# A change to a kernel

A Trainium2 kernel in Tile. Each change is traced through the code before it is run; then its result is given, and at the end why.

## The inputs

From the reference program:

~~~python
D_MODEL = 1024
BATCH = 1
SEQ = 512
DEPTH = 1
LRU_WIDTH = D_MODEL // 4
LRU_BLOCKS = 4
LRU_BLOCK_W = LRU_WIDTH // LRU_BLOCKS
LRU_CONV = 4
LRU_C = 8.0
GLA_HEADS = 4
GLA_DV = (D_MODEL // 4) // GLA_HEADS
GLA_DK = GLA_DV // 2
GLA_GATE_RANK = 16
GLA_TAU = 16.0
GLA_CHUNK = 64
MOBA_HEADS = 8
MOBA_DH = (D_MODEL // 2) // MOBA_HEADS
MOBA_BLOCK = 256
MOBA_TOPK = 3
MOBA_Q_CHUNK = 128
REL_BUCKETS = 32
REL_MAX_DIST = 128
D_FF = -(-8 * D_MODEL // (3 * 256)) * 256
GLA_QK_W = GLA_HEADS * GLA_DK
GLA_V_W = GLA_HEADS * GLA_DV
MOBA_W = MOBA_HEADS * MOBA_DH
D_MIX = LRU_WIDTH + GLA_V_W + MOBA_W
IN_SPLITS = (LRU_WIDTH, LRU_WIDTH, GLA_QK_W, GLA_QK_W, GLA_V_W, GLA_GATE_RANK, GLA_V_W, MOBA_W, MOBA_W, MOBA_W)
D_IN = sum(IN_SPLITS)
RMS_EPS = 1e-6
NEG_INF = -1e30
kernel_name = "hymba_rglru_gla_moba_sandwich"
_drawn_inputs = setup_inputs
def setup_inputs(seed: int = 0) -> dict:
    key = jax.random.key(seed)
    ks = jax.random.split(key, 24)
    f32 = jnp.float32
    L = DEPTH
    def nrm(k, shape, scale):
        return jax.random.normal(k, shape, f32) * scale
    u = jax.random.uniform(ks[12], (L, LRU_WIDTH), f32, 0.9, 0.999) ** (1.0 / LRU_C)
    return {
        'x': nrm(ks[0], (BATCH, SEQ, D_MODEL), 1.0),
        'pre_mix_norm': 1.0 + nrm(ks[1], (L, D_MODEL), 0.02),
        'post_mix_norm': 1.0 + nrm(ks[2], (L, D_MODEL), 0.02),
        'pre_ffn_norm': 1.0 + nrm(ks[3], (L, D_MODEL), 0.02),
        'post_ffn_norm': 1.0 + nrm(ks[4], (L, D_MODEL), 0.02),
        'w_in': nrm(ks[5], (L, D_MODEL, D_IN), D_MODEL ** -0.5),
        'w_out': nrm(ks[6], (L, D_MIX, D_MODEL), D_MIX ** -0.5),
        'lru_conv_w': nrm(ks[7], (L, LRU_CONV, LRU_WIDTH), LRU_CONV ** -0.5),
        'lru_conv_b': nrm(ks[8], (L, LRU_WIDTH), 0.01),
        'lru_wa': nrm(ks[9], (L, LRU_BLOCKS, LRU_BLOCK_W, LRU_BLOCK_W), LRU_BLOCK_W ** -0.5),
        'lru_ba': nrm(ks[10], (L, LRU_WIDTH), 0.01),
        'lru_wx': nrm(ks[11], (L, LRU_BLOCKS, LRU_BLOCK_W, LRU_BLOCK_W), LRU_BLOCK_W ** -0.5),
        'lru_bx': nrm(ks[13], (L, LRU_WIDTH), 0.01),
        'lru_lambda': jnp.log(u) - jnp.log1p(-u),
        'gla_gate_w2': nrm(ks[14], (L, GLA_GATE_RANK, GLA_QK_W), GLA_GATE_RANK ** -0.5),
        'gla_gate_b': nrm(ks[15], (L, GLA_QK_W), 0.01),
        'gla_norm': 1.0 + nrm(ks[16], (L, GLA_V_W), 0.02),
        'rel_bias': nrm(ks[17], (REL_BUCKETS, MOBA_HEADS), 0.2),
        'w_ffn_gate': nrm(ks[18], (L, D_MODEL, D_FF), D_MODEL ** -0.5),
        'w_ffn_up': nrm(ks[19], (L, D_MODEL, D_FF), D_MODEL ** -0.5),
        'w_ffn_down': nrm(ks[20], (L, D_FF, D_MODEL), D_FF ** -0.5),
    }
def setup_inputs(seed=0):
    import zlib
    import numpy as np
    out = dict(_drawn_inputs(seed))
    spreads = {}
    factors = {'post_mix_norm': 3.405,
     'pre_ffn_norm': 3.634,
     'post_ffn_norm': 17.602,
     'lru_ba': 64.0,
     'lru_bx': 64.0,
     'gla_gate_b': 8.0,
     'gla_norm': 4.248,
     'lru_conv_b': 4.052,
     'rel_bias': 3.23}
    for name, (base, spread) in spreads.items():
        noise = np.random.default_rng([zlib.crc32(name.encode()), seed]).standard_normal(out[name].shape)
        drawn = base * np.exp(spread * noise) if base else spread * noise
        out[name] = __import__('jax').numpy.asarray(drawn.astype(out[name].dtype))
    for name, factor in factors.items():
        out[name] = (out[name] * factor).astype(out[name].dtype)
    return out
~~~

## The kernel

This version passes the check below.

~~~python
from contextlib import ExitStack
import numpy as np
import concourse.bass as bass
import concourse.tile as tile
from concourse import mybir
from concourse._compat import with_exitstack
from concourse.masks import make_identity
F32 = mybir.dt.float32
F32R = mybir.dt.float32r
AF = mybir.ActivationFunctionType
ALU = mybir.AluOpType
AX = mybir.AxisListType
PSUM = bass.MemoryType.PSUM
DRAM = bass.MemoryType.DRAM
S = 512
D = 1024
DC = D // 128
NT = S // 128
DFF = 2816
NF = DFF // 128
EPS = 1e-6
NEG = -1e30
HEADS = 8
BUCKETS = 32
REL_MAX = 128
ZW = 383
WARM = (19, 0)
LRU_D = 8.7
LRU_E = 1.6
GLA_D = 3.9
GLA_0 = 1.0
LATE_LO = True
LOADS = (1, 2, 2, 4)
START = "S0 R0 C00 C01 T01 D0 B1 R1 T00 H00 W1 L00 C11 C10 M00 H01 T11 L01 S2 T10 R2 H10 L10 H11 M01 M10 L11 M11 C20 T20 C21 W2 B3 T21 H20 R3 L20 M02 H21 M12 M20 C30 T30 H30 C31 L21 M21 M22 L30 T31 M30 H31 L31 M31 M32"
Z_D = 11.2
QK_D = 0.0
ENG = {mybir.EngineType.PE}
FINE_ATT = True
FINE_LRU = True
SM_D = 2.9
NEXT_D = 0.3
PT_D = 2.1
PT_0 = 3.2
KV_A = 4.2
KV_B = 0.0
ON_D = 1.8
GLR_D = 3.9
KET_D = 5.3
LRU_S = 2.9
LRU_0 = 4.3
QB = 1
QKB = 2
SPR_D = 0.3
def bucket_starts():
    n = np.arange(S)
    nf = np.maximum(n, 1).astype(np.float32)
    half = BUCKETS // 2
    large = half + (np.log(nf / np.float32(half)) / np.float32(np.log(REL_MAX / half))
                    * np.float32(BUCKETS - half)).astype(np.int32)
    b = np.where(n < half, n, np.minimum(large, BUCKETS - 1))
    return [int(np.searchsorted(b, i)) for i in range(BUCKETS)] + [S]
class Weave:
    def __init__(self):
        self.now = 0.0
        self.side = []
    def add(self, gen, delay=0.0):
        self.side.append([self.now + delay, gen, None])
    def run(self):
        for item in list(self.side):
            while item[0] <= self.now and (item[2] is None or item[2]()):
                item[2] = None
                step = next(item[1], None)
                if step is None:
                    self.side.remove(item)
                    break
                if callable(step):
                    item[2] = step
                    continue
                self.now += step[0]
                item[0] = self.now + step[1]
                break
    def main(self, dur, fn):
        fn()
        self.now += dur
        self.run()
    def drain(self, idle=0.3):
        while self.side:
            self.now += idle
            self.run()
@with_exitstack
def tile_hybrid_layer(ctx: ExitStack, tc: tile.TileContext,
                      x, pre_mix_norm, post_mix_norm, pre_ffn_norm, post_ffn_norm, w_in, w_out,
                      conv_w, conv_b, wa, ba, wx, bx, lam, gate_w2, gate_b, gla_norm, rel_bias,
                      w_gate, w_up, w_down, out):
    nc = tc.nc
    V = nc.vector
    pool = lambda **k: ctx.enter_context(tc.tile_pool(**k))
    const = pool(name="const", bufs=1)
    wraw = pool(name="wraw", bufs=4)
    whl = pool(name="whl", bufs=4)
    small = pool(name="small", bufs=8)
    psum = pool(name="psum", bufs=4, space=PSUM)
    dram = pool(name="dram", bufs=1, space=DRAM)
    W = Weave()
    w_in, w_out, w_gate, w_up, w_down = (w[0] for w in (w_in, w_out, w_gate, w_up, w_down))
    def bank(tag):
        return psum.tile([128, 512], F32, name=tag, tag=tag)
    def split_psum(ph, hi, lo, scale=None):
        if scale is None:
            nc.scalar.activation(hi, ph, AF.Copy)
            V.tensor_tensor(out=lo, in0=ph, in1=hi.bitcast(F32), op=ALU.subtract)
        else:
            nc.scalar.activation(hi, ph, AF.Copy, scale=scale)
            V.scalar_tensor_tensor(out=lo, in0=ph, scalar=scale, in1=hi.bitcast(F32),
                                   op0=ALU.mult, op1=ALU.subtract)
    def split_sbuf(t, hi, lo, eng=None):
        nc.scalar.activation(hi, t, AF.Copy)
        (eng or V).tensor_tensor(out=lo, in0=t, in1=hi.bitcast(F32), op=ALU.subtract)
    def col_chunk(w, c0, nch, col, width):
        return w[c0 * 128:(c0 + nch) * 128, col:col + width].rearrange("(c p) n -> p c n", p=128)
    chunks = []
    def add(key, src, late=False):
        chunks.append((key, src, late))
    def add_cols(key, w, col, width=256, cuts=(4, 4)):
        c0 = 0
        for i, n in enumerate(cuts):
            add((key, i), col_chunk(w, c0, n, col, width))
            c0 += n
    GV_CUTS = (3, 3, 2)
    MV_CUTS = (2, 2, 2, 2)
    add_cols("gv", w_in, 768, 272, GV_CUTS)
    add_cols("lru_x", w_in, 0)
    add_cols("gqk", w_in, 512)
    add_cols("mq0", w_in, 1296)
    add_cols("mk0", w_in, 1808)
    add_cols("mv", w_in, 2320, 512, MV_CUTS)
    add_cols("mq1", w_in, 1552)
    add_cols("mk1", w_in, 2064)
    add_cols("lru_g", w_in, 256)
    add_cols("g_out", w_in, 1040)
    KORD = [4, 5, 0, 1, 2, 3, 6, 7]
    for i, k in enumerate(KORD):
        add(("wo", k), w_out[k * 128:(k + 1) * 128, :], i >= 4)
    for f in range(0, NF, 2):
        add_cols(("gate", f), w_gate, f * 128)
        add_cols(("up", f), w_up, f * 128)
    for f in range(NF):
        add(("down", f), w_down[f * 128:(f + 1) * 128, :])
    where = {c[0]: i for i, c in enumerate(chunks)}
    ready = {}
    state = dict(fine=True, load=0, split=0, ahead=0)
    late = {}
    def pump_load(n):
        while state["load"] < min(n, len(chunks)):
            key, src, _ = chunks[state["load"]]
            t = wraw.tile([128, 1024], F32, name="wraw")
            if len(src.shape) == 3:
                w = src.shape[1] * src.shape[2]
                dst = t[:, :w].rearrange("p (c n) -> p c n", c=src.shape[1])
            else:
                w = src.shape[1]
                dst = t[:, :w]
            nc.sync.dma_start(dst, src)
            ready[key] = (t, w, src.shape)
            state["load"] += 1
    def pump_split(n, eng=None):
        while state["split"] < min(n, len(chunks)):
            key, src, lt = chunks[state["split"]]
            if lt and "pool" not in late:
                break
            pump_load(state["split"] + 1)
            t, w, shp = ready[key]
            p = late["pool"] if lt else whl
            hi = p.tile([128, 1024], F32R, name="whi")
            lo = p.tile([128, 1024], F32R, name="wlo")
            for c in (slice(0, w // 2), slice(w // 2, w)) if state["fine"] else (slice(0, w),):
                split_sbuf(t[:, c], hi[:, c], lo[:, c], eng)
            if len(shp) == 3:
                hi, lo = (q[:, :w].rearrange("p (c n) -> p c n", c=shp[1]) for q in (hi, lo))
            ready[key] = (hi, lo)
            state["split"] += 1
    def get(key, ahead=None):
        i = where[key]
        ahead = state["ahead"] if ahead is None else ahead
        pump_split(i + 1)
        pump_load(i + 5)
        pump_split(i + 1 + ahead)
        return ready[key]
    mixp = tc.alloc_tile_pool(name="mixp", bufs=1, side="left")
    mixH = mixp.tile([128, 8, S], F32R, name="mixH")
    mixL = mixp.tile([128, 8, S], F32R, name="mixL")
    htp = tc.alloc_tile_pool(name="htp", bufs=1, side="left")
    hH = htp.tile([128, DC, S], F32R, name="hH")
    hL = htp.tile([128, DC, S], F32R, name="hL")
    sp = tc.alloc_tile_pool(name="startp", bufs=2, side="right")
    def rstd_of(ss, n, width):
        v = small.tile([128, 16], F32, name="rs")
        V.tensor_scalar(out=v[:, :n], in0=ss, scalar1=1.0 / width, scalar2=EPS, op0=ALU.mult, op1=ALU.add)
        o = small.tile([128, 16], F32, name="rstd")
        nc.gpsimd.tensor_tensor(out=o[:, :n], in0=v[:, :n], in1=mhalf[:, :n], op=ALU.pow)
        return o
    def square(t, pl, cs=slice(0, D)):
        junk = pl.tile([128, D], F32, name="nh")
        ss = small.tile([128, 1], F32, name="ss")
        nc.scalar.activation(junk[:, cs], xt[t][:, cs], AF.Square, accum_out=ss)
        return ss
    def transpose_half(t, h, dst_hi, dst_lo, half):
        p = bank("at")
        for c in range(4):
            cc = half * 4 + c
            nc.tensor.transpose(p[:, c * 128:(c + 1) * 128], h[:, cc * 128:(cc + 1) * 128], ident)
        pv = p.rearrange("p (c n) -> p c n", c=4)
        sl = (slice(None), slice(half * 4, half * 4 + 4), slice(t * 128, (t + 1) * 128))
        split_psum(pv, dst_hi[sl], dst_lo[sl])
    def post_norm(pl, po, xtile, g, dst=None):
        ss = small.tile([128, 2], F32, name="ss2")
        rs = small.tile([128, 2], F32, name="rs2")
        y = []
        for half in range(2):
            cs = slice(half * 512, (half + 1) * 512)
            junk = pl.tile([128, 512], F32, name="pj")
            nc.scalar.activation(junk, po[half], AF.Square, accum_out=ss[:, half:half + 1])
            if half == 0:
                V.tensor_scalar(out=ss[:, 0:1], in0=ss[:, 0:1], scalar1=EPS * D, scalar2=None, op0=ALU.add)
            else:
                V.tensor_scalar(out=rs[:, 0:1], in0=ss[:, 1:2], scalar1=ss[:, 0:1], scalar2=1.0 / D,
                                op0=ALU.add, op1=ALU.mult)
                nc.gpsimd.tensor_tensor(out=rs[:, 1:2], in0=rs[:, 0:1], in1=mhalf[:, :1], op=ALU.pow)
            yy = pl.tile([128, 512], F32, name="py")
            V.tensor_tensor(out=yy, in0=po[half], in1=g[:, cs], op=ALU.mult)
            y.append(yy)
        for half in range(2):
            cs = slice(half * 512, (half + 1) * 512)
            V.scalar_tensor_tensor(out=xtile[:, cs], in0=y[half], scalar=rs[:, 1:2], in1=xtile[:, cs],
                                   op0=ALU.mult, op1=ALU.add)
            if dst is not None:
                nc.sync.dma_start(dst[:, cs], xtile[:, cs])
    def mm3(ps, lh, ll, rh, rl, start, stop):
        nc.tensor.matmul(ps, lhsT=lh, rhs=rh, start=start, stop=False)
        nc.tensor.matmul(ps, lhsT=lh, rhs=rl, start=False, stop=False)
        nc.tensor.matmul(ps, lhsT=ll, rhs=rh, start=False, stop=stop)
    def unit_fm(ps, key, rh, rl, i, j, c, tok=slice(0, S)):
        hi, lo = get((key, i))
        cs = slice(j * 128, (j + 1) * 128)
        cc = 4 * i + c
        mm3(ps[j][:, tok], hi[:, c, cs], lo[:, c, cs], rh[:, cc, tok], rl[:, cc, tok], cc == 0, cc == DC - 1)
    def part_fm(ps, key, rh, rl, i, tok=slice(0, S), js=(0, 1)):
        for j in js:
            for c in range(4):
                W.main(0.645 * (tok.stop - tok.start) / S, lambda: unit_fm(ps, key, rh, rl, i, j, c, tok))
    def proj_fm(key):
        ps = [bank("mm") for _ in range(2)]
        for i in range(2):
            part_fm(ps, key, hH, hL, i)
        return ps
    def part_tm(o, key, width, cuts, t, i, late_lo=False):
        ts = slice(t * 128, (t + 1) * 128)
        c0 = sum(cuts[:i])
        def one(c, k):
            hi, lo = get((key, i))
            cc = c0 + c
            lhs, rhs = ((hH, hi), (hH, lo), (hL, hi))[k]
            nc.tensor.matmul(o, lhsT=lhs[:, cc, ts], rhs=rhs[:, c, :], start=cc == 0 and k == 0,
                             stop=cc == DC - 1 and k == 2)
        if late_lo:
            for k in range(3):
                for c in range(cuts[i]):
                    W.main(0.215 * width / S, lambda: one(c, k))
        else:
            for c in range(cuts[i]):
                def unit():
                    for k in range(3):
                        one(c, k)
                W.main(0.645 * width / S, unit)
    def proj_tm(key, width, cuts):
        ps = [bank("mm") for _ in range(NT)]
        for i in range(len(cuts)):
            for t in range(NT):
                part_tm(ps[t][:, :width], key, width, cuts, t, i)
        return ps
    HALVES = (slice(0, S // 2), slice(S // 2, S))
    xt = [sp.tile([128, D], F32, name=f"x{t}", bufs=1) for t in range(NT)]
    gsb = sp.tile([128, D], F32, name="gsb", bufs=1)
    for t, n in enumerate(LOADS):
        nc.sync.dma_start(xt[t], x[0, t * 128:(t + 1) * 128])
        if t == 0:
            nc.sync.dma_start(gsb, pre_mix_norm.broadcast_to([128, D]))
        pump_load(n)
    ident = const.tile([128, 128], F32)
    make_identity(nc, ident)
    mhalf = const.tile([128, 16], F32)
    nc.gpsimd.memset(mhalf, -0.5)
    NV = 19
    vcol = const.tile([128, NV], F32)
    vecs = {}
    def vec(name, j):
        c = vecs[name] + j
        return vcol[:, c:c + 1]
    pe_order = ctx.enter_context(tc.manual_schedule(engines=ENG))
    with tc.manual_schedule():
        wm = bank("mm")
        for i in range(WARM[0]):
            nc.tensor.transpose(wm[:, :128], ident, ident)
        for i in range(WARM[1]):
            nc.tensor.transpose(wm[:, :128], ident, ident)
        h = [sp.tile([128, D], F32, name=f"h{t}", bufs=1) for t in range(NT)]
        sums, rstd, tp, gv = {}, {}, {}, [bank("mm") for _ in range(NT)]
        def sq_act(t):
            sums[t] = square(t, sp)
        def sq_dve(t):
            junk = sp.tile([128, D], F32, name="nh")
            sums[t] = small.tile([128, 1], F32, name="ss")
            V.tensor_tensor_reduce(out=junk, in0=xt[t], in1=xt[t], op0=ALU.mult, op1=ALU.add,
                                   scale=1.0, scalar=0.0, accum_out=sums[t])
        def sq_both(t):
            a = square(t, sp, slice(0, D // 2))
            junk = sp.tile([128, D], F32, name="nh")
            b = small.tile([128, 1], F32, name="ss")
            cs = slice(D // 2, D)
            V.tensor_tensor_reduce(out=junk[:, cs], in0=xt[t][:, cs], in1=xt[t][:, cs], op0=ALU.mult, op1=ALU.add,
                                   scale=1.0, scalar=EPS * D, accum_out=b)
            sums[t] = (a, b)
        def rs(t):
            if isinstance(sums[t], tuple):
                a, b = sums[t]
                v = small.tile([128, 1], F32, name="ss")
                V.tensor_scalar(out=v, in0=a, scalar1=b, scalar2=1.0 / D, op0=ALU.add, op1=ALU.mult)
                rstd[t] = small.tile([128, 16], F32, name="rstd")
                nc.gpsimd.tensor_tensor(out=rstd[t][:, :1], in0=v, in1=mhalf[:, :1], op=ALU.pow)
            else:
                rstd[t] = rstd_of(sums[t], 1, D)
        def scale(t, half):
            cs = slice(half * 512, (half + 1) * 512)
            V.scalar_tensor_tensor(out=h[t][:, cs], in0=xt[t][:, cs], scalar=rstd[t][:, 0:1], in1=gsb[:, cs],
                                   op0=ALU.mult, op1=ALU.mult)
        def flip(t, half):
            p = tp[t, half] = bank("at")
            for c in range(4):
                cc = half * 4 + c
                nc.tensor.transpose(p[:, c * 128:(c + 1) * 128], h[t][:, cc * 128:(cc + 1) * 128], ident)
        def part(t, half):
            sl = (slice(None), slice(half * 4, half * 4 + 4), slice(t * 128, (t + 1) * 128))
            return tp[t, half].rearrange("p (c n) -> p c n", c=4), hH[sl], hL[sl]
        def hi(t, half):
            p, a, b = part(t, half)
            nc.scalar.activation(a, p, AF.Copy)
        def lo(t, half):
            p, a, b = part(t, half)
            V.tensor_tensor(out=b, in0=p, in1=a.bitcast(F32), op=ALU.subtract)
        def wsplit(i, eng):
            pump_split(i + 1, eng)
        def mm(t, i):
            part_tm(gv[t][:, :272], "gv", 272, GV_CUTS, t, i, LATE_LO)
        ops = dict(B=sq_both, S=sq_act, Q=sq_dve, R=rs, C=scale, T=flip, H=hi, L=lo, M=mm,
                   W=lambda i: wsplit(i, nc.gpsimd), D=lambda i: wsplit(i, V))
        for step in START.split():
            ops[step[0]](*(int(c) for c in step[1:]))
        state["ahead"] = 2
        state["fine"] = FINE_LRU
    sp.release()
    qkp = tc.alloc_tile_pool(name="qkp", bufs=1, side="right")
    vrow = const.tile([NV, 128], F32)
    r = 0
    for name, src, n in (("conv_w", conv_w, 8), ("conv_b", conv_b, 2), ("ba", ba, 2), ("bx", bx, 2),
                         ("lam", lam, 2), ("gate_b", gate_b, 1), ("gla_norm", gla_norm, 2)):
        if name == "conv_w":
            src = src[0].rearrange("w (a b) -> (w a) b", b=128)
        else:
            src = src.rearrange("o (a b) -> (o a) b", b=128)
        nc.sync.dma_start(vrow[r:r + n, :], src)
        vecs[name] = r
        r += n
    bdw = {}
    for nm, w in (("wa", wa), ("wx", wx)):
        t = htp.tile([128, 2, 128], F32, name=f"bd_{nm}")
        V.memset(t, 0.0)
        for half in range(2):
            nc.sync.dma_start(t[half * 64:(half + 1) * 64, :, half * 64:(half + 1) * 64],
                                w[0].rearrange("(j e) i o -> e i j o", e=2)[half])
        bdw[nm] = t
    gw2 = htp.tile([16, 128], F32, name="gw2")
    nc.sync.dma_start(gw2, gate_w2[0])
    pv = bank("at")
    nc.tensor.transpose(pv[:, :NV], vrow, ident[:NV, :NV])
    V.tensor_copy(vcol, pv[:, :NV])
    gp = tc.alloc_tile_pool(name="gp", bufs=1, side="right")
    def tg(shape=(128, S)):
        t = gp.tile([128, S + 3], F32, name="g", tag="g", bufs=12)
        if len(shape) == 3:
            return t[:, :shape[1] * shape[2]].rearrange("p (a b) -> p a b", a=shape[1])
        return t[:shape[0], :shape[1]]
    lamv = vcol[:, vecs["lam"]:vecs["lam"] + 2]
    sc = htp.tile([128, 16], F32, name="sc")
    e, z, z2, acc, m, w8, w4 = (sc[:, 2 * i:2 * i + 2] for i in range(7))
    lru_h = []
    vtok = gp.tile([128, NT, 256], F32, name="vtok")
    glr = gp.tile([128, NT, 16], F32, name="glr")
    rmask = htp.tile([128, 8, 64], F32, name="rmask")
    amask = htp.tile([128, 128], F32, name="amask")
    def softplus_lam():
        V.tensor_scalar(out=z, in0=lamv, scalar1=-1.0, scalar2=None, op0=ALU.mult)
        V.tensor_scalar(out=m, in0=z, scalar1=0.0, scalar2=None, op0=ALU.max)
        V.tensor_tensor(out=z, in0=lamv, in1=z, op=ALU.max)
        nc.scalar.activation(e, z, AF.Exp, scale=-1.0)
        V.tensor_scalar(out=z, in0=e, scalar1=2.0, scalar2=None, op0=ALU.add)
        V.reciprocal(z, z)
        V.tensor_tensor(out=z, in0=z, in1=e, op=ALU.mult)
        V.tensor_tensor(out=z2, in0=z, in1=z, op=ALU.mult)
        V.tensor_scalar(out=acc, in0=z2, scalar1=1.0 / 15, scalar2=1.0 / 13, op0=ALU.mult, op1=ALU.add)
        for d in (11, 9, 7, 5, 3, 1):
            V.tensor_tensor(out=acc, in0=acc, in1=z2, op=ALU.mult)
            V.tensor_scalar(out=acc, in0=acc, scalar1=1.0 / d, scalar2=None, op0=ALU.add)
        V.tensor_tensor(out=acc, in0=acc, in1=z, op=ALU.mult)
        V.scalar_tensor_tensor(out=m, in0=acc, scalar=2.0, in1=m, op0=ALU.mult, op1=ALU.add)
        V.tensor_scalar(out=w8, in0=m, scalar1=-8.0, scalar2=None, op0=ALU.mult)
        V.tensor_scalar(out=w4, in0=m, scalar1=4.0, scalar2=None, op0=ALU.mult)
    def lru_gen(ps):
        xcs, rs, us, las, lts = [], [], [], [], []
        for j in range(2):
            xp = tg((128, S + 3))
            V.memset(xp[:, 0:3], 0.0)
            nc.scalar.activation(xp[:, 3:], ps[j], AF.Copy)
            xc = tg()
            V.tensor_scalar(out=xc, in0=xp[:, 0:S], scalar1=vec("conv_w", j), scalar2=vec("conv_b", j),
                            op0=ALU.mult, op1=ALU.add)
            for w in range(1, 4):
                V.scalar_tensor_tensor(out=xc, in0=xp[:, w:w + S], scalar=vec("conv_w", 2 * w + j), in1=xc,
                                       op0=ALU.mult, op1=ALU.add)
            xcs.append(xc)
        softplus_lam()
        yield 0.0, LRU_D
        for j in range(2):
            pr, pi = bank("at"), bank("at")
            nc.tensor.matmul(pr, lhsT=bdw["wa"][:, j, :], rhs=xcs[j], start=True, stop=True)
            nc.tensor.matmul(pi, lhsT=bdw["wx"][:, j, :], rhs=xcs[j], start=True, stop=True)
            rr, u = tg(), tg()
            nc.scalar.activation(rr, pr, AF.Sigmoid, bias=vec("ba", j))
            nc.scalar.activation(u, pi, AF.Sigmoid, bias=vec("bx", j))
            V.tensor_tensor(out=u, in0=u, in1=xcs[j], op=ALU.mult)
            rs.append(rr)
            us.append(u)
            yield 1.71, LRU_S
        yield 0.0, LRU_E
        for j in range(2):
            a, tt = tg(), tg()
            nc.scalar.activation(a, rs[j], AF.Exp, scale=w8[:, j:j + 1])
            nc.scalar.activation(tt, rs[j], AF.Tanh, scale=w4[:, j:j + 1])
            las.append(a)
            lts.append(tt)
        for j in range(2):
            nc.scalar.activation(lts[j], lts[j], AF.Sqrt)
        for j in range(2):
            mult = tg()
            V.scalar_tensor_tensor(out=mult, in0=las[j], scalar=1.0, in1=lts[j], op0=ALU.add, op1=ALU.mult)
            V.memset(mult[:, 0:1], 1.0)
            V.tensor_tensor(out=us[j], in0=us[j], in1=mult, op=ALU.mult)
            hh = mixp.tile([128, S], F32, name=f"lruh{j}")
            V.tensor_tensor_scan(out=hh, data0=las[j], data1=us[j], initial=0.0, op0=ALU.mult, op1=ALU.add)
            lru_h.append(hh)
    got = {}
    ygla = []
    def gla_gen():
        pgl = bank("at")
        for t in range(NT):
            nc.tensor.transpose(pgl[:16, t * 128:(t + 1) * 128], glr[:, t, :], ident)
        glrT = tg((16, S))
        V.tensor_copy(glrT, pgl[:16, :])
        yield 0.43, GLR_D
        pz = bank("at")
        nc.tensor.matmul(pz, lhsT=gw2, rhs=glrT, start=True, stop=True)
        ga, gm, cum, e1 = tg(), tg(), tg(), tg()
        nc.scalar.activation(ga, pz, AF.Abs, bias=vec("gate_b", 0))
        V.tensor_scalar(out=gm, in0=pz, scalar1=vec("gate_b", 0), scalar2=0.0, op0=ALU.add, op1=ALU.min)
        nc.scalar.activation(ga, ga, AF.Exp, scale=-1.0)
        nc.scalar.activation(ga, ga, AF.Ln, bias=1.0)
        V.tensor_tensor(out=gm, in0=gm, in1=ga, op=ALU.subtract)
        V.tensor_tensor_scan(out=cum, data0=rmask.rearrange("p a b -> p (a b)"), data1=gm, initial=0.0,
                             op0=ALU.mult, op1=ALU.add)
        e2, e3 = tg(), tg()
        nc.scalar.activation(e1, cum, AF.Exp, scale=1.0 / 16)
        nc.scalar.activation(e2, cum, AF.Exp, scale=-1.0 / 16)
        cum3 = cum.rearrange("p (a b) -> p a b", b=64)
        V.tensor_tensor(out=e3.rearrange("p (a b) -> p a b", b=64),
                        in0=cum3[:, :, 63:64].to_broadcast([128, 8, 64]), in1=cum3, op=ALU.subtract)
        nc.scalar.activation(e3, e3, AF.Exp, scale=1.0 / 16)
        yield 0.86, Z_D
        yield lambda: "gqk" in got
        ps = got["gqk"]
        qd, kd, ke = tg(), tg(), tg()
        V.tensor_tensor(out=ke, in0=ps[1], in1=e3, op=ALU.mult)
        V.scalar_tensor_tensor(out=qd, in0=ps[0], scalar=32.0 ** -0.5, in1=e1, op0=ALU.mult, op1=ALU.mult)
        V.tensor_tensor(out=kd, in0=ps[1], in1=e2, op=ALU.mult)
        qdz = gp.tile([128, NT, 4, 128], F32, name="qdz")
        nc.gpsimd.memset(qdz, 0.0)
        for h in range(4):
            hs = slice(32 * h, 32 * h + 32)
            nc.scalar.activation(qdz[hs, :, h, :], qd[hs].rearrange("p (t n) -> p t n", t=NT), AF.Copy)
        yield 0.0, GLA_D
        pk = bank("at")
        for t in range(NT):
            nc.tensor.transpose(pk[:, t * 128:(t + 1) * 128], ke[:, t * 128:(t + 1) * 128], ident)
        ket = tg((128, NT, 128))
        nc.scalar.activation(ket.rearrange("p a b -> p (a b)"), pk, AF.Copy)
        stt = gp.tile([128, 8, 256], F32, name="stt")
        nc.gpsimd.memset(stt[:, 1:, :], 0.0)
        yield 0.43, KET_D
        def kv(c):
            t, cc = divmod(c, 2)
            pkv = bank("at")
            cs = slice(64 * cc, 64 * cc + 64)
            nc.tensor.matmul(pkv[:, :256], lhsT=ket[cs, t, :], rhs=vtok[cs, t, :], start=True, stop=True)
            for h in range(4):
                hs, vs = slice(32 * h, 32 * h + 32), slice(64 * h, 64 * h + 64)
                if c == 0:
                    V.tensor_copy(stt[hs, 1, vs], pkv[hs, vs])
                else:
                    V.scalar_tensor_tensor(out=stt[hs, c + 1, vs], in0=stt[hs, c, vs],
                                           scalar=e1[hs, 64 * c + 63:64 * c + 64], in1=pkv[hs, vs],
                                           op0=ALU.mult, op1=ALU.add)
        on = gp.tile([128, NT, 256], F32, name="on")
        for t in range(NT):
            pa = bank("at")
            ts = slice(t * 128, (t + 1) * 128)
            nc.tensor.matmul(pa, lhsT=kd[:, ts], rhs=qdz[:, t].rearrange("p a b -> p (a b)"),
                             start=True, stop=True)
            at = tg((128, 4, 128))
            V.tensor_tensor(out=at, in0=pa.rearrange("p (a b) -> p a b", a=4),
                            in1=amask[:, None, :].to_broadcast([128, 4, 128]), op=ALU.mult)
            kv(2 * t)
            yield 1.3, KV_A
            if 2 * t + 1 < 7:
                kv(2 * t + 1)
            po = bank("at")
            for h in range(4):
                vs = slice(64 * h, 64 * h + 64)
                nc.tensor.matmul(po[:, vs], lhsT=at[:, h, :], rhs=vtok[:, t, vs], start=h == 0, stop=False,
                                 skip_group_check=True)
            for cc in range(2):
                c = 2 * t + cc
                if c:
                    cs = slice(64 * cc, 64 * cc + 64)
                    nc.tensor.matmul(po[cs, :256], lhsT=qd[:, 64 * c:64 * c + 64], rhs=stt[:, c, :],
                                     start=False, stop=True, skip_group_check=True)
            sq = gp.tile([128, 256], F32, name="sq", bufs=2)
            nc.scalar.activation(sq, po[:, :256], AF.Square)
            ss = small.tile([128, 4], F32, name="ss4")
            V.tensor_reduce(out=ss, in_=sq.rearrange("p (a b) -> p a b", a=4), axis=AX.X, op=ALU.add)
            rstd = rstd_of(ss, 4, 64)
            V.tensor_tensor(out=on[:, t].rearrange("p (a b) -> p a b", a=4),
                            in0=po[:, :256].rearrange("p (a b) -> p a b", a=4),
                            in1=rstd[:, :4, None].to_broadcast([128, 4, 64]), op=ALU.mult)
            yield 2.2, KV_B
        yield 0.0, ON_D
        for j in range(2):
            p = bank("at")
            for t in range(NT):
                nc.tensor.transpose(p[:, t * 128:(t + 1) * 128], on[:, t, j * 128:(j + 1) * 128], ident)
            y = mixp.tile([128, S], F32, name=f"ygla{j}")
            nc.scalar.activation(y, p, AF.Copy, scale=vec("gla_norm", j))
            ygla.append(y)
            yield 0.43, 0.2
    nc.gpsimd.memset(rmask, 1.0)
    nc.gpsimd.memset(rmask[:, :, 0:1], 0.0)
    nc.gpsimd.memset(amask, 1.0)
    nc.gpsimd.affine_select(out=amask, in_=amask, pattern=[[1, 128]], compare_op=ALU.is_ge, fill=0.0,
                            base=0, channel_multiplier=-1)
    nc.gpsimd.memset(amask[0:64, 64:128], 0.0)
    starts = bucket_starts()
    relT = htp.tile([HEADS, BUCKETS], F32, name="relT")
    nc.sync.dma_start(relT, rel_bias.rearrange("b h -> h b"))
    rel31 = htp.tile([128, HEADS], F32, name="rel31")
    nc.sync.dma_start(rel31, rel_bias[BUCKETS - 1:BUCKETS, :].broadcast_to([128, HEADS]))
    for t in (relT, rel31):
        nc.gpsimd.tensor_scalar(out=t, in0=t, scalar1=-1.0, scalar2=None, op0=ALU.mult)
    brev = htp.tile([HEADS, ZW], F32, name="brev")
    nc.gpsimd.memset(brev[:, 256:ZW], -NEG)
    for b in range(BUCKETS):
        lo, hi = starts[b], min(starts[b + 1], 256)
        if hi > lo:
            nc.gpsimd.tensor_copy(brev[:, 256 - hi:256 - lo],
                                  relT[:, b:b + 1].to_broadcast([HEADS, hi - lo]))
    bscr = dram.tile([HEADS, 128, ZW], F32, name="bscr")
    nc.gpsimd.dma_start(bscr, brev[:, None, :].to_broadcast([HEADS, 128, ZW]))
    def spread(dst, e, row, src):
        es = slice(64 * e, 64 * e + 64)
        nc.sync.dma_start(dst[64 * row:64 * row + 64, e, :].bitcast(F32), src[es].bitcast(F32))
    def spread_gen(dst, hi, lo):
        for e in range(2):
            spread(dst, e, e, hi)
            spread(dst, e, 1 - e, lo)
        yield 0.0, 0.0
    def evac_q(ps):
        o = []
        for j in range(2):
            hi = qkp.tile([128, S], F32R, name="qh", bufs=QB)
            lo = qkp.tile([128, S], F32R, name="ql", bufs=QB)
            split_psum(ps[j], hi, lo, -0.125)
            qs = qkp.tile([128, 2, S], F32R, name="qs", bufs=QKB)
            W.add(spread_gen(qs, hi, lo), SPR_D)
            o.append(qs)
        return o
    def evac_k(ps):
        o = []
        for j in range(2):
            hi = qkp.tile([128, S], F32R, name="kh", bufs=QB)
            lo = qkp.tile([128, S], F32R, name="kl", bufs=QKB)
            split_psum(ps[j], hi, lo)
            ks = qkp.tile([128, 2, S], F32R, name="ks", bufs=QKB)
            W.add(spread_gen(ks, hi, hi), SPR_D)
            o.append((ks, lo))
        return o
    for t in range(NT):
        V.tensor_copy(glr[:, t, :], gv[t][:, 256:272])
        nc.scalar.activation(vtok[:, t, :], gv[t][:, :256], AF.Copy)
    W.add(gla_gen(), GLA_0)
    W.add(lru_gen(proj_fm("lru_x")), LRU_0)
    W.run()
    got["gqk"] = proj_fm("gqk")
    qk = {}
    q0 = evac_q(proj_fm("mq0"))
    qk[0] = list(zip(q0, evac_k(proj_fm("mk0"))))
    psv = proj_tm("mv", 512, MV_CUTS)
    assert len(ygla) == 2, W.now
    W.drain()
    gp.release()
    ap = tc.alloc_tile_pool(name="ap", bufs=1, side="right")
    v2 = ap.tile([128, NT, HEADS, 128], F32R, name="v2")
    for t in range(NT):
        split_psum(psv[t].rearrange("p (h d) -> p h d", h=HEADS), v2[:, t, :, 0:64], v2[:, t, :, 64:128])
    trev = {}
    def load_trev(h):
        t = ap.tile([128, S], F32, name="trev", bufs=2)
        nc.gpsimd.tensor_copy(t[:, 0:256], rel31[:, h:h + 1].to_broadcast([128, 256]))
        nc.gpsimd.dma_start(t[:, 256:512], bass.AP(tensor=bscr.tensor, offset=bscr.offset + h * 128 * ZW + 127,
                                                   ap=[[ZW - 1, 128], [1, 256]]))
        trev[h] = t
    cur = {}
    done = set()
    def att_gen(h):
        g, j, e = h // 4, (h // 2) % 2, h % 2
        yield lambda: g in qk
        qs, (ks, kl) = qk[g][j]
        es = slice(64 * e, 64 * e + 64)
        if h not in trev:
            load_trev(h)
        if h + 1 < HEADS:
            load_trev(h + 1)
        T = trev.pop(h)
        P = []
        rsum = small.tile([128, 4], F32, name="rsum")
        rr = small.tile([128, 4], F32, name="rr")
        for t in range(NT):
            n = 128 * (t + 1)
            ts = slice(t * 128, (t + 1) * 128)
            s = bank("at")
            nc.tensor.matmul(s[:, :n], lhsT=qs[:, e, ts], rhs=ks[:, e, :n], start=True, stop=False)
            nc.tensor.matmul(s[:, :n], lhsT=qs[es, e, ts], rhs=kl[es, :n], start=False, stop=True)
            pt = ap.tile([128, n], F32, name=f"P{t}", bufs=2)
            mx = small.tile([128, 1], F32, name="mx")
            V.tensor_tensor_reduce(out=pt, in0=s[:, :n], in1=T[:, S - n:], op0=ALU.add, op1=ALU.min,
                                   scale=1.0, scalar=3.0e38, accum_out=mx)
            nc.scalar.activation(pt, pt, AF.Exp, scale=-1.0, bias=mx, accum_out=rsum[:, t:t + 1])
            V.reciprocal(rr[:, t:t + 1], rsum[:, t:t + 1])
            V.tensor_scalar(out=pt, in0=pt, scalar1=rr[:, t:t + 1], scalar2=None, op0=ALU.mult)
            P.append(pt)
            yield 0.107 * (t + 1), QK_D if t < NT - 1 else SM_D
        if h + 1 < HEADS:
            W.add(att_gen(h + 1), NEXT_D)
        po = bank("at")
        prev = None
        def av(kt, hi, lo):
            n = S - 128 * kt
            o = po[:, kt * 128:]
            nc.tensor.matmul(o, lhsT=v2[:, kt, h, :], rhs=hi[:, :n], start=kt == 0, stop=False)
            nc.tensor.matmul(o, lhsT=v2[:, kt, h, :], rhs=lo[:, :n], start=False, stop=kt == NT - 1)
            return 2 * n / 2400.0
        for kt in range(NT):
            n = S - 128 * kt
            p = bank("at")
            for t in range(kt, NT):
                nc.tensor.transpose(p[:, (t - kt) * 128:(t - kt + 1) * 128],
                                    P[t][:, kt * 128:(kt + 1) * 128], ident)
            hi = ap.tile([128, S], F32R, name="ph", bufs=3)
            lo = ap.tile([128, S], F32R, name="pl", bufs=3)
            split_psum(p[:, :n], hi[:, :n], lo[:, :n])
            d = 0.107 * (NT - kt)
            if prev:
                d += av(*prev)
            prev = (kt, hi, lo)
            yield d, PT_D if kt else PT_0
        d = av(*prev)
        if e == 0:
            cur["yt"] = ap.tile([128, S], F32, name="yt", bufs=2)
        yt = cur["yt"]
        ol = ap.tile([64, S], F32, name="ol", bufs=1)
        nc.scalar.activation(ol, po[64:128, :], AF.Copy)
        V.tensor_tensor(out=yt[es, :], in0=po[0:64, :], in1=ol, op=ALU.add)
        if e == 1:
            split_sbuf(yt, mixH[:, 4 + h // 2, :], mixL[:, 4 + h // 2, :])
        done.add(h)
        yield d, 0.0
    def set_qk():
        qk[1] = list(zip(q1, k1))
        yield 0.0, 0.0
    load_trev(0)
    state["fine"] = FINE_ATT
    W.add(att_gen(0), 0.5)
    q1 = evac_q(proj_fm("mq1"))
    k1 = evac_k(proj_fm("mk1"))
    W.add(set_qk(), SPR_D + 0.5)
    def gate_mix(ps, func, other, j0):
        for j in range(2):
            gl = ap.tile([128, S], F32, name="gl", bufs=1)
            nc.scalar.activation(gl, ps[j], func)
            V.tensor_tensor(out=gl, in0=gl, in1=other[j], op=ALU.mult)
            split_sbuf(gl, mixH[:, j0 + j, :], mixL[:, j0 + j, :])
    gate_mix(proj_fm("lru_g"), AF.Gelu_apprx_tanh, lru_h, 0)
    gate_mix(proj_fm("g_out"), AF.Silu, ygla, 2)
    htp.release()
    late["pool"] = tc.alloc_tile_pool(name="wlate", bufs=4, side="left")
    po = {}
    def wo_unit(t, i):
        k = KORD[i]
        while k >= 4 and not {2 * (k - 4), 2 * (k - 4) + 1} <= done:
            W.now += 0.3
            W.run()
        ts = slice(t * 128, (t + 1) * 128)
        hi, lo = get(("wo", k))
        for half in range(2):
            cs = slice(half * 512, (half + 1) * 512)
            W.main(0.645, lambda: mm3(po[t][half], mixH[:, k, ts], mixL[:, k, ts], hi[:, cs], lo[:, cs],
                                      i == 0, i == 7))
    for t in range(2):
        po[t] = [bank("mm"), bank("mm")]
        for i in range(6):
            wo_unit(t, i)
    W.drain()
    ap.release()
    qkp.release()
    gains = tc.alloc_tile_pool(name="gains", bufs=2, side="right")
    g2 = gains.tile([128, D], F32, name="gain")
    nc.sync.dma_start(g2, post_mix_norm.broadcast_to([128, D]))
    xres = tc.alloc_tile_pool(name="xres", bufs=1, side="right")
    xt = []
    for t in range(NT):
        a = xres.tile([128, D], F32, name=f"xr{t}")
        nc.sync.dma_start(a, x[0, t * 128:(t + 1) * 128])
        xt.append(a)
    h2p = tc.alloc_tile_pool(name="h2p", bufs=1, side="right")
    h2H = h2p.tile([128, DC, S], F32R, name="h2H")
    h2L = h2p.tile([128, DC, S], F32R, name="h2L")
    np_ = tc.alloc_tile_pool(name="np", bufs=2, side="right")
    g3 = gains.tile([128, D], F32, name="gain")
    nc.sync.dma_start(g3, pre_ffn_norm.broadcast_to([128, D]))
    hn = {}
    def tr(t):
        for half in range(2):
            transpose_half(t, hn[t], h2H, h2L, half)
    def norms(t):
        post_norm(np_, po[t], xt[t], g2)
        rs = rstd_of(square(t, np_), 1, D)
        hn[t] = np_.tile([128, D], F32, name="hn")
        V.scalar_tensor_tensor(out=hn[t], in0=xt[t], scalar=rs[:, 0:1], in1=g3, op0=ALU.mult, op1=ALU.mult)
    for t in range(2):
        for i in range(6, 8):
            wo_unit(t, i)
        norms(t)
    for t in range(2, NT):
        po[t] = [bank("mm"), bank("mm")]
        for i in range(8):
            if i == 4 and t == 2:
                tr(0)
            if i == 7 and t == 2:
                tr(1)
            if i == 7 and t == 3:
                tr(2)
            wo_unit(t, i)
        norms(t)
    pss0 = {nm: [bank(tag), bank(tag)] for nm, tag in (("gate", "mm"), ("up", "at"))}
    for tok in HALVES:
        for nm in ("gate", "up"):
            for i in range(2):
                if tok is HALVES[0] and nm == "up" and i == 1:
                    tr(NT - 1)
                part_fm(pss0[nm], (nm, 0), h2H, h2L, i, tok)
    np_.release()
    late["pool"].release()
    mixp.release()
    state["fine"] = False
    g4 = gains.tile([128, D], F32, name="gain")
    nc.sync.dma_start(g4, post_ffn_norm.broadcast_to([128, D]))
    atp = tc.alloc_tile_pool(name="atp", bufs=1, side="left")
    aH = atp.tile([128, NF, S], F32R, name="aH")
    aL = atp.tile([128, NF, S], F32R, name="aL")
    fp = tc.alloc_tile_pool(name="fp", bufs=2, side="left")
    for f in range(0, NF, 2):
        pss = pss0
        if f:
            pss = {nm: [bank(tag), bank(tag)] for nm, tag in (("gate", "mm"), ("up", "at"))}
            for nm in ("gate", "up"):
                for i in range(2):
                    part_fm(pss[nm], (nm, f), h2H, h2L, i)
        for j in range(2):
            sg = fp.tile([128, S], F32, name="sg")
            nc.scalar.activation(sg, pss["gate"][j], AF.Silu)
            V.tensor_tensor(out=sg, in0=pss["up"][j], in1=sg, op=ALU.mult)
            split_sbuf(sg, aH[:, f + j, :], aL[:, f + j, :])
    fp.release()
    h2p.release()
    op = tc.alloc_tile_pool(name="op", bufs=2, side="right")
    po = [[bank(tg_), bank(tg_)] for tg_ in ("mm", "mm", "at", "at")]
    LAST = 4
    def down(f, t, halves=(0, 1)):
        hi, lo = get(("down", f))
        ts = slice(t * 128, (t + 1) * 128)
        for half in halves:
            cs = slice(half * 512, (half + 1) * 512)
            mm3(po[t][half], aH[:, f, ts], aL[:, f, ts], hi[:, cs], lo[:, cs], f == 0, f == NF - 1)
    for f in range(NF - LAST):
        for t in range(NT):
            down(f, t)
    for t in range(NT):
        for fs in ((NF - LAST, NF - 1), (NF - 1, NF)) if t == 0 else ((NF - LAST, NF),):
            for half in range(2):
                for f in range(*fs):
                    down(f, t, (half,))
        post_norm(op, po[t], xt[t], g4, out[0, t * 128:(t + 1) * 128])
    op.release()
    xres.release()
    gains.release()
    atp.release()
_INS = ['x', 'pre_mix_norm', 'post_mix_norm', 'pre_ffn_norm', 'post_ffn_norm', 'w_in', 'w_out',
        'lru_conv_w', 'lru_conv_b', 'lru_wa', 'lru_ba', 'lru_wx', 'lru_bx', 'lru_lambda',
        'gla_gate_w2', 'gla_gate_b', 'gla_norm', 'rel_bias', 'w_ffn_gate', 'w_ffn_up', 'w_ffn_down']
_OUTS = [((1, 512, 1024), 'float32')]
def kernel(**inputs):
    import concourse.bacc as _bacc
    from concourse.bass_utils import run_bass_kernel_spmd as _run
    nc = _bacc.Bacc("TRN2", target_bir_lowering=False, num_devices=1)
    arrays, args = {}, []
    for name in _INS:
        a = np.ascontiguousarray(inputs[name])
        arrays[f"in_{name}_dram"] = a
        args.append(nc.dram_tensor(f"in_{name}_dram", a.shape, mybir.dt.from_np(a.dtype),
                                   kind="ExternalInput").ap())
    for i, (shape, dtype) in enumerate(_OUTS):
        args.append(nc.dram_tensor(f"out_{i}_dram", shape, mybir.dt.from_np(np.dtype(dtype)),
                                   kind="ExternalOutput").ap())
    with tile.TileContext(nc) as tc:
        tile_hybrid_layer(tc, *args)
    r = _run(nc, [arrays], core_ids=[0])
    return r.results[0]["out_0_dram"]
~~~

## The check

Each version is built for the chip and then run in the instruction-level simulator with its race detector on. The run must end, and the outputs must be finite and agree with the reference within bounds. A version can fail by a data race, a semaphore race, a deadlock, NaN or inf, wrong values, a read of memory that it has not written, or a refusal by the build. The simulator fills memory that was never written with NaN and refuses most reads of bytes that still belong to an earlier tile. Tile gives a tile its slot at its first write; tiles of one tag take their slots in the order in which the code first writes them, while other ready work may be reordered; a deadlock over slots is found when the kernel is built. The race detector takes semaphore waits and drains, with what follows from them, as order. Queue order serves between TensorE's matmuls and transposes, except in the row-tile case below; on another engine it does not order a compute instruction's write after an earlier compute instruction's read, whatever the distance. It also counts as data races, when nothing orders them, two engines on one PSUM bank and 32-partition quadrant, reads included; two matmuls from different row tiles of one tiling mode into one bank and quadrant; and two Pool instructions in which different Q7 cores both read or both write the same 16 partitions, the cores being counted from each operand's start partition. A wait on an engine's compute instruction covers its earlier compute instructions. Most reads of SBUF or PSUM bytes last written under another tensor's name are refused, padding included.

## Change 1, to the kernel above

~~~diff
--- before.py
+++ after.py
@@ -359,6 +359,7 @@
         state["fine"] = FINE_LRU
     sp.release()
     qkp = tc.alloc_tile_pool(name="qkp", bufs=1, side="right")
+    kz = [qkp.tile([128, 2, S], F32R, name=f"kz{j}") for j in range(2)]
     vrow = const.tile([NV, 128], F32)
     r = 0
     for name, src, n in (("conv_w", conv_w, 8), ("conv_b", conv_b, 2), ("ba", ba, 2), ("bx", bx, 2),
@@ -385,7 +386,7 @@
     V.tensor_copy(vcol, pv[:, :NV])
     gp = tc.alloc_tile_pool(name="gp", bufs=1, side="right")
     def tg(shape=(128, S)):
-        t = gp.tile([128, S + 3], F32, name="g", tag="g", bufs=12)
+        t = gp.tile([128, S + 3], F32, name="g", tag="g", bufs=10)
         if len(shape) == 3:
             return t[:, :shape[1] * shape[2]].rearrange("p (a b) -> p a b", a=shape[1])
         return t[:shape[0], :shape[1]]
@@ -393,6 +394,7 @@
     sc = htp.tile([128, 16], F32, name="sc")
     e, z, z2, acc, m, w8, w4 = (sc[:, 2 * i:2 * i + 2] for i in range(7))
     lru_h = []
+    ket = gp.tile([128, NT, 2, 128], F32, name="ket")
     vtok = gp.tile([128, NT, 256], F32, name="vtok")
     glr = gp.tile([128, NT, 16], F32, name="glr")
     rmask = htp.tile([128, 8, 64], F32, name="rmask")
@@ -450,7 +452,7 @@
         for j in range(2):
             nc.scalar.activation(lts[j], lts[j], AF.Sqrt)
         for j in range(2):
-            mult = tg()
+            mult = lts[j]
             V.scalar_tensor_tensor(out=mult, in0=las[j], scalar=1.0, in1=lts[j], op0=ALU.add, op1=ALU.mult)
             V.memset(mult[:, 0:1], 1.0)
             V.tensor_tensor(out=us[j], in0=us[j], in1=mult, op=ALU.mult)
@@ -499,24 +501,27 @@
         pk = bank("at")
         for t in range(NT):
             nc.tensor.transpose(pk[:, t * 128:(t + 1) * 128], ke[:, t * 128:(t + 1) * 128], ident)
-        ket = tg((128, NT, 128))
-        nc.scalar.activation(ket.rearrange("p a b -> p (a b)"), pk, AF.Copy)
+        for c in range(2):
+            nc.scalar.activation(ket[half(c), :, c, :], pk[half(c), :].rearrange("p (a b) -> p a b", a=NT), AF.Copy)
         stt = gp.tile([128, 8, 256], F32, name="stt")
         nc.gpsimd.memset(stt[:, 1:, :], 0.0)
         yield 0.43, KET_D
-        def kv(c):
-            t, cc = divmod(c, 2)
+        def kv(t):
             pkv = bank("at")
-            cs = slice(64 * cc, 64 * cc + 64)
-            nc.tensor.matmul(pkv[:, :256], lhsT=ket[cs, t, :], rhs=vtok[cs, t, :], start=True, stop=True)
-            for h in range(4):
-                hs, vs = slice(32 * h, 32 * h + 32), slice(64 * h, 64 * h + 64)
-                if c == 0:
-                    V.tensor_copy(stt[hs, 1, vs], pkv[hs, vs])
-                else:
-                    V.scalar_tensor_tensor(out=stt[hs, c + 1, vs], in0=stt[hs, c, vs],
-                                           scalar=e1[hs, 64 * c + 63:64 * c + 64], in1=pkv[hs, vs],
-                                           op0=ALU.mult, op1=ALU.add)
+            for c in range(2 * t, min(2 * t + 2, 7)):
+                ps = pkv[:, 256 * (c % 2):256 * (c % 2) + 256]
+                nc.tensor.matmul(ps, lhsT=ket[:, t, c % 2, :], rhs=vtok[:, t, :], start=True, stop=True,
+                                 skip_group_check=True)
+            for c in range(2 * t, min(2 * t + 2, 7)):
+                ps = pkv[:, 256 * (c % 2):256 * (c % 2) + 256]
+                for h in range(4):
+                    hs, vs = slice(32 * h, 32 * h + 32), slice(64 * h, 64 * h + 64)
+                    if c == 0:
+                        V.tensor_copy(stt[hs, 1, vs], ps[hs, vs])
+                    else:
+                        V.scalar_tensor_tensor(out=stt[hs, c + 1, vs], in0=stt[hs, c, vs],
+                                               scalar=e1[hs, 64 * c + 63:64 * c + 64], in1=ps[hs, vs],
+                                               op0=ALU.mult, op1=ALU.add)
         on = gp.tile([128, NT, 256], F32, name="on")
         for t in range(NT):
             pa = bank("at")
@@ -526,10 +531,8 @@
             at = tg((128, 4, 128))
             V.tensor_tensor(out=at, in0=pa.rearrange("p (a b) -> p a b", a=4),
                             in1=amask[:, None, :].to_broadcast([128, 4, 128]), op=ALU.mult)
-            kv(2 * t)
-            yield 1.3, KV_A
-            if 2 * t + 1 < 7:
-                kv(2 * t + 1)
+            kv(t)
+            yield 1.72 if t < NT - 1 else 1.3, KV_A
             po = bank("at")
             for h in range(4):
                 vs = slice(64 * h, 64 * h + 64)
@@ -549,7 +552,7 @@
             V.tensor_tensor(out=on[:, t].rearrange("p (a b) -> p a b", a=4),
                             in0=po[:, :256].rearrange("p (a b) -> p a b", a=4),
                             in1=rstd[:, :4, None].to_broadcast([128, 4, 64]), op=ALU.mult)
-            yield 2.2, KV_B
+            yield 1.75, KV_B
         yield 0.0, ON_D
         for j in range(2):
             p = bank("at")
@@ -559,6 +562,8 @@
             nc.scalar.activation(y, p, AF.Copy, scale=vec("gla_norm", j))
             ygla.append(y)
             yield 0.43, 0.2
+    for scr in (ket, kz[0].bitcast(F32), kz[1].bitcast(F32)):
+        nc.gpsimd.memset(scr, 0.0)
     nc.gpsimd.memset(rmask, 1.0)
     nc.gpsimd.memset(rmask[:, :, 0:1], 0.0)
     nc.gpsimd.memset(amask, 1.0)
@@ -581,33 +586,36 @@
                                   relT[:, b:b + 1].to_broadcast([HEADS, hi - lo]))
     bscr = dram.tile([HEADS, 128, ZW], F32, name="bscr")
     nc.gpsimd.dma_start(bscr, brev[:, None, :].to_broadcast([HEADS, 128, ZW]))
-    def spread(dst, e, row, src):
-        es = slice(64 * e, 64 * e + 64)
-        nc.sync.dma_start(dst[64 * row:64 * row + 64, e, :].bitcast(F32), src[es].bitcast(F32))
-    def spread_gen(dst, hi, lo):
+    def half(e):
+        return slice(64 * e, 64 * e + 64)
+    def cross_gen(dst, srcs):
         for e in range(2):
-            spread(dst, e, e, hi)
-            spread(dst, e, 1 - e, lo)
+            nc.sync.dma_start(dst[half(1 - e), e, :].bitcast(F32), srcs[e].bitcast(F32))
         yield 0.0, 0.0
     def evac_q(ps):
         o = []
         for j in range(2):
-            hi = qkp.tile([128, S], F32R, name="qh", bufs=QB)
+            qs = qkp.tile([128, 2, S], F32R, name="qs", bufs=QKB)
             lo = qkp.tile([128, S], F32R, name="ql", bufs=QB)
-            split_psum(ps[j], hi, lo, -0.125)
-            qs = qkp.tile([128, 2, S], F32R, name="qs", bufs=QKB)
-            W.add(spread_gen(qs, hi, lo), SPR_D)
+            for e in range(2):
+                nc.scalar.activation(qs[half(e), e, :], ps[j][half(e), :], AF.Copy, scale=-0.125)
+            for e in range(2):
+                V.scalar_tensor_tensor(out=lo[half(e), :], in0=ps[j][half(e), :], scalar=-0.125,
+                                       in1=qs[half(e), e, :].bitcast(F32), op0=ALU.mult, op1=ALU.subtract)
+            W.add(cross_gen(qs, [lo[half(e), :] for e in range(2)]), SPR_D)
             o.append(qs)
         return o
     def evac_k(ps):
         o = []
         for j in range(2):
-            hi = qkp.tile([128, S], F32R, name="kh", bufs=QB)
-            lo = qkp.tile([128, S], F32R, name="kl", bufs=QKB)
-            split_psum(ps[j], hi, lo)
             ks = qkp.tile([128, 2, S], F32R, name="ks", bufs=QKB)
-            W.add(spread_gen(ks, hi, hi), SPR_D)
-            o.append((ks, lo))
+            for e in range(2):
+                nc.scalar.activation(ks[half(e), e, :], ps[j][half(e), :], AF.Copy)
+            for e in range(2):
+                V.tensor_tensor(out=kz[j][half(e), e, :], in0=ps[j][half(e), :],
+                                in1=ks[half(e), e, :].bitcast(F32), op=ALU.subtract)
+            W.add(cross_gen(ks, [ks[half(e), e, :] for e in range(2)]), SPR_D)
+            o.append((ks, kz[j]))
         return o
     for t in range(NT):
         V.tensor_copy(glr[:, t, :], gv[t][:, 256:272])
@@ -654,7 +662,7 @@
             ts = slice(t * 128, (t + 1) * 128)
             s = bank("at")
             nc.tensor.matmul(s[:, :n], lhsT=qs[:, e, ts], rhs=ks[:, e, :n], start=True, stop=False)
-            nc.tensor.matmul(s[:, :n], lhsT=qs[es, e, ts], rhs=kl[es, :n], start=False, stop=True)
+            nc.tensor.matmul(s[:, :n], lhsT=qs[:, e, ts], rhs=kl[:, e, :n], start=False, stop=True)
             pt = ap.tile([128, n], F32, name=f"P{t}", bufs=2)
             mx = small.tile([128, 1], F32, name="mx")
             V.tensor_tensor_reduce(out=pt, in0=s[:, :n], in1=T[:, S - n:], op0=ALU.add, op1=ALU.min,
~~~

### Trace

1. The hunks, in diff order.
 - New `kz0`, `kz1` in `qkp`: `[128, 2, S]` F32R, 4096 B per partition each, one slot each.
 - Tag `g` goes from 12 to 10 slots.
 - `ket` becomes a named `gp` tile `[128, NT, 2, 128]`, 4096 B.
 - `mult` becomes `lts[j]`, in place.
 - The evacuation of `pk` goes by 64-partition halves.
 - `kv(t)` computes two chunks in one "at" bank with K=128.
 - The gla yields change to 1.72/1.3 and 1.75.
 - Pool memsets for `ket` and both `kz`.
 - `half(e)` and `cross_gen` replace `spread`; `qh`, `kh`, `kl` go; ACT writes the own half of `qs`/`ks` directly.
 - The second score matmul uses all 128 partitions.

2. Space. In `qkp`, `qh` 2048 + `kh` 2048 + `kl` 2×2048 = 8192 B leave and 2×4096 B arrive: net 0. In `gp`, two slots of 515×4 = 2060 B leave (4120 B before padding) and `ket` brings 4096 B. No growth.

3. The name `half`. The outer function also has `for half in range(2)` for `bdw`, before `def half(e)`, and another in the final down loop. Is `half(c)` ever called while it is an integer? `gla_gen` first runs after `W.add(gla_gen(), GLA_0)`, below the def. The last `evac_k` is far above the down loop. `wo_unit`, `post_norm` and `tr` have their own local. `ket` is no longer assigned in `gla_gen`, so it resolves to the outer tile.

4. `ket` contents. The Pool memset covers it all, then ACT writes `ket[half(c), :, c, :]` (64×4×128) from `pk[half(c), :]` viewed as 64×4×128. Plane 0 holds rows 0-63 and zeros below; plane 1 the reverse. `ket[:, t, c % 2, :]` against `vtok[:, t, :]` thus sums one 64-token chunk, plus zeros times finite values.

5. `kv`. t=0: c=0,1 into columns 0-255 and 256-511 of one bank, both with `start=True`. Does the second start destroy the first result? On trn2, the Trainium skill's PSUM page says `first_mm` clears the bits of the bank, not the data, and nothing accumulates here afterwards. DVE reads come after both matmuls in code. Writes reach `stt` 1 and 2; `po` at t=0 reads only 1. t=1 writes 3, 4; `po` reads 2, 3. t=3: `range(6, 7)`, writes 7; `po` reads 6, 7. Every plane is written in time. Both matmuls use the full row tile, so no row-tile conflict arises.

6. In-place `mult`: `(las + 1) * lts` reads and writes the same elements of `lts[j]`, and Sqrt precedes it. Harmless.

7. Tag `g` with ten slots; the weave is run by hand from the add of `gla_gen` (0).
 - 1.29: `glrT`. 6.2: `ga, gm, cum, e1, e2, e3`, leaving e1, e2, e3.
 - `lru_x` ends at 11.61, so lru is due at 15.91 and runs at 16.1: two `xp`, two `xc`. Live with e1-e3: 7.
 - 22.6: `ke, qd, kd`; live 8, then e2, e3 die. 25.2: `rr0, u0`. 27.5: `ke` dies. 29.9: `rr1, u1`; live e1, qd, kd, rr0, u0, rr1, u1 = 7.
 - 33.5: `at` for t=0: 8. 37.2: `a0, tt0` make 10; rr0 dies and `a1` takes its slot: 10 again.
 - `tt1` finds e1, qd, kd, at, u0, u1, rr1, a0, tt0, a1. rr1 is freed only by `tt1` itself. Is this a cycle?

8. The `at` slot is freed by the t=0 `po` matmuls, emitted at 39.8. They need `at`, `vtok`, `stt` and an "at" bank. PE instructions ahead are the rest of mq0 and three units of mk0. mk0's "mm" banks were those of gqk, freed by the reads making ke, qd, kd; none waits on `tt1`. No later `g` tile precedes `po`. So `tt1` waits and then gets a slot: a stall, not a deadlock. Later `at` tiles come with the lru tiles dying.

9. `assert len(ygla) == 2`. From 39.8 each t costs about 8.5, so the second `ygla` is appended near 71. mk0 and mv leave 45 units of 0.645 (29.0) plus about 12.6 of side time, ending near 81. It holds.

10. `qs`, `ks`. The old `qs` had hi of head e in `half(e)` and lo in `half(1 - e)`. ACT now writes the former and the DMA copies `lo[half(e)]` into the latter: identical. For `ks` the DMA copies `ks[half(e), e]` to `ks[half(1 - e), e]`, disjoint partitions, both sides viewed F32, so no cast. `kz` holds k-lo in `half(e)` of plane e and zero elsewhere; the matmul gives q_hi·k_lo + q_lo·0, as before. DVE operands all start on one partition with one PSUM input.

11. `kz` is one tile for both groups, whereas `kl` was a fresh tile per call. Are heads 0-3's reads emitted before `evac_k(proj_fm("mk1"))` overwrites it? Clock 0 at `W.add(att_gen(0), 0.5)`; mq1 is units 1-16, mk1 17-32.
 - Head 0 scores: units 1-4 (now 3.65), due 6.55; unit 9 adds head 1.
 - Head 1: units 10-13 (11.70), due 14.60; unit 17 (14.815) adds head 2.
 - Head 2: units 18-21 (19.96), due 22.86; unit 25 (23.18) adds head 3 at 23.48.
 - Head 3: units 26, 27, 28, 29 (27.15).
 Its last score matmul is emitted at unit 29, before the overwrite after unit 32. Head 4 waits at `yield lambda: g in qk`. The write-after-read is tracked in that order. The margin is three units, yet the order is fixed at build.

12. New stall: ACT's write of group 1's second `qs` needs heads 2-3's scores, emitted by unit 29. mq1 and mk1 hold the four "mm" banks; lru_g's first bank comes after unit 32. No cycle. Group 1's cross DMAs are added before `set_qk` and due earlier, so head 4 follows them.

13. `kz[j].bitcast(F32)` memset: a 4-byte SBUF write on Pool starting at partition 0, legal there. F32R matmuls already read bytes written through F32 views by DMA; whether the builder treats a memset otherwise is not visible.

14. Weighing. No certain fault was found. The riskiest new access is the single-buffered `kz` overwrite, closed by head 3's scores at unit 29 ahead of `k1 = evac_k(...)`. Next is `tt1`'s slot, closed by the independent `po` matmul. The version is expected to pass.

Verdict before the run: it passes the check (chance of passing: 86 in 100).

### Result

The version passed the check. It also gave the right result on a Trainium2 chip.

## Why change 1 passed

A near version was refused by the build:

~~~text
ValueError: Not enough space for pool "ap" with 50 kb per partition, max_allocated=0 in MemoryType.SB. There was 47.21875 kb per partition left
  Pool allocated at kernel.py:635
  line 859, in kernel: tile_hybrid_layer(tc, *args)
~~~

From that version to this one (the hunks that bear on the fault; 7 others are left out):

~~~diff
--- before.py
+++ after.py
@@ -586,20 +587,21 @@
     bscr = dram.tile([HEADS, 128, ZW], F32, name="bscr")
     nc.gpsimd.dma_start(bscr, brev[:, None, :].to_broadcast([HEADS, 128, ZW]))
-    def spread(dst, e, row, src):
-        es = slice(64 * e, 64 * e + 64)
-        nc.sync.dma_start(dst[64 * row:64 * row + 64, e, :].bitcast(F32), src[es].bitcast(F32))
-    def spread_gen(dst, hi, lo):
+    def half(e):
+        return slice(64 * e, 64 * e + 64)
+    def cross_gen(dst, srcs):
         for e in range(2):
-            spread(dst, e, e, hi)
-            spread(dst, e, 1 - e, lo)
+            nc.sync.dma_start(dst[half(1 - e), e, :].bitcast(F32), srcs[e].bitcast(F32))
         yield 0.0, 0.0
     def evac_q(ps):
         o = []
         for j in range(2):
-            hi = qkp.tile([128, S], F32R, name="qh", bufs=QB)
+            qs = qkp.tile([128, 2, S], F32R, name="qs", bufs=QKB)
             lo = qkp.tile([128, S], F32R, name="ql", bufs=QB)
-            split_psum(ps[j], hi, lo, -0.125)
-            qs = qkp.tile([128, 2, S], F32R, name="qs", bufs=QKB)
-            W.add(spread_gen(qs, hi, lo), SPR_D)
+            for e in range(2):
+                nc.scalar.activation(qs[half(e), e, :], ps[j][half(e), :], AF.Copy, scale=-0.125)
+            for e in range(2):
+                V.scalar_tensor_tensor(out=lo[half(e), :], in0=ps[j][half(e), :], scalar=-0.125,
+                                       in1=qs[half(e), e, :].bitcast(F32), op0=ALU.mult, op1=ALU.subtract)
+            W.add(cross_gen(qs, [lo[half(e), :] for e in range(2)]), SPR_D)
             o.append(qs)
         return o
@@ -607,11 +609,11 @@
         o = []
         for j in range(2):
-            hi = qkp.tile([128, S], F32R, name="kh", bufs=QB)
-            nc.scalar.activation(hi, ps[j], AF.Copy)
+            ks = qkp.tile([128, 2, S], F32R, name="ks", bufs=QKB)
             for e in range(2):
-                es = slice(64 * e, 64 * e + 64)
-                V.tensor_tensor(out=kz[j][es, e, :], in0=ps[j][es, :], in1=hi[es, :].bitcast(F32), op=ALU.subtract)
-            ks = qkp.tile([128, 2, S], F32R, name="ks", bufs=QKB)
-            W.add(spread_gen(ks, hi, hi), SPR_D)
+                nc.scalar.activation(ks[half(e), e, :], ps[j][half(e), :], AF.Copy)
+            for e in range(2):
+                V.tensor_tensor(out=kz[j][half(e), e, :], in0=ps[j][half(e), :],
+                                in1=ks[half(e), e, :].bitcast(F32), op=ALU.subtract)
+            W.add(cross_gen(ks, [ks[half(e), e, :] for e in range(2)]), SPR_D)
             o.append((ks, kz[j]))
         return o
~~~

The tightest place is space. At `ap = tc.alloc_tile_pool(...)`, `gp` is already released but `qkp` still stands, so every tag in `qkp` counts.

In the passing version `qkp` holds `kz0` and `kz1` (2×4096 B), `qs` (2×4096 B), `ks` (2×4096 B) and `ql` (2048 B): 26 KiB, the same as before the change. The 8192 B of the two `kz` tiles are paid for by dropping `qh`, `kh` and the two slots of `kl`.

The near version has `kz` as well but keeps `hi = qkp.tile([128, S], F32R, name="qh", bufs=QB)` and the same line for `kh`, 2048 B each. Its `qkp` is 30 KiB.

The message says that 47.21875 kb were left and that `ap` needs 50. That need recounts as `v2` 16, `trev` 4, `P0` to `P3` 10, `ph` 6, `pl` 6, `yt` 4, `ol` 2 and `gl` 2. Giving back 4 KiB leaves 51.21875, so `ap` fits with 1.21875 to spare.

What gives it back is `nc.scalar.activation(qs[half(e), e, :], ...)` and its twin for `ks`: the high part is evacuated straight into the operand tile, with no staging tile. The other half comes by `cross_gen`. The deciding rule, that all live pools must fit together, comes from the message; the sizes come from the code.

The trace in hindsight. The forecast was right. Step 2 decided it: `qh`, `kh` and `kl` leave 8192 B and two `kz` tiles take 8192 B, "net 0", which is the balance the near version missed by 4 KiB. The trace did not name `ap` as the pool with little room and ranked the `kz` overwrite as the riskiest access.

The recount agrees: `tt1` finds ten live `g` tiles, the second `ygla` comes at 70.63 against an end of 81.38, and head 3's last scores are emitted at unit 29 of 32.

Step 13 left open whether the builder accepts the memset through `kz[j].bitcast(F32)`; the pass settles that. It also settles that the stalls of steps 8 and 12 are not deadlocks.

To carry over. When a change adds full-width zero-padded operand tiles to a pool that outlives its neighbour, add up that pool's tags, staging tiles included, at the next large allocation. Here writing the high part directly into `qs` and `ks` pays for half of the two `kz` tiles.
